# A change to a kernel

A Trainium2 kernel in Tile for eight cores. Each change is traced through the code before it is run; then its result is given, and at the end why.

## The inputs

From the reference program:

~~~python
D_MODEL = 1024
BATCH = 1
SEQ = 512
DEPTH = 1
N_MEM = 256
D_MIX = D_MODEL
POOL_WIDTH = D_MIX // 2
POOL_WINDOWS = (2, 4, 8, 16)
POOL_GROUPS = len(POOL_WINDOWS)
POOL_GROUP_DIM = POOL_WIDTH // POOL_GROUPS
SGU_WIDTH = D_MIX - POOL_WIDTH
SGU_HEADS = 4
SGU_HEAD_DIM = SGU_WIDTH // SGU_HEADS
CHUNK = 128
D_IN_PROJ = POOL_WIDTH + 2 * SGU_WIDTH
XATTN_HEADS = 4
XATTN_HEAD_DIM = D_MODEL // XATTN_HEADS
D_FF = 2816
CONV_WIDTH = 3
EPS = 1e-6
ATTN_HEADS = 8
HEAD_DIM = 64
ATTN_WIDTH = ATTN_HEADS * HEAD_DIM
CONV_WIDTH_2 = D_MODEL - ATTN_WIDTH
CONV_KERNEL = 31
FFN_KERNEL = 3
BLOCK_Q = 128
IN_WIDTH = 3 * ATTN_WIDTH + 2 * CONV_WIDTH_2
_drawn_inputs = setup_float32
def setup_float32(seed=0):
    out = dict(first_inputs(seed))
    for name, value in second_inputs(seed + 1).items():
        if name != "x":
            out[name + "_2"] = value
    return out
def setup_float32(seed=0):
    import zlib
    import numpy as np
    out = dict(_drawn_inputs(seed))
    spreads = {}
    factors = {'sgu_g': 3.735,
     'sgu_b': 2.856,
     'norm_xattn_g': 8.0,
     'mem_norm_g': 7.955,
     'conv_b': 4.377,
     'norm1_g_2': 5.606,
     'q_norm_g_2': 8.0,
     'k_norm_g_2': 8.0,
     'conv_dw_b_2': 8.0,
     'conv_ln_g_2': 24.484,
     'conv_ln_b_2': 47.431,
     'norm2_g_2': 5.4,
     'ffn_dw_b_2': 31.167,
     'norm_ffn_g': 3.893}
    for name, (base, spread) in spreads.items():
        noise = np.random.default_rng([zlib.crc32(name.encode()), seed]).standard_normal(out[name].shape)
        drawn = base * np.exp(spread * noise) if base else spread * noise
        out[name] = __import__('jax').numpy.asarray(drawn.astype(out[name].dtype))
    for name, factor in factors.items():
        out[name] = (out[name] * factor).astype(out[name].dtype)
    return out
def setup_inputs():
    return {k: jnp.asarray(v).astype(jnp.bfloat16) for k, v in setup_float32(0).items()}
~~~

## The kernel

This version passes the check below. Parts that the changes do not touch are left out, as marked.

~~~python
import numpy as np
import ml_dtypes
import concourse.bass as bass
from concourse import mybir
BF = mybir.dt.bfloat16
F16 = mybir.dt.float16
F32 = mybir.dt.float32
I32 = mybir.dt.int32
A = mybir.ActivationFunctionType
O = mybir.AluOpType
AX = mybir.AxisListType
G = [list(range(8))]
EPS = 1e-6
C8 = ("core_a", "core_b", "hbm")
def input_shard_spec():
    return {
        "wk": (None, None, C8),
        "wv": (None, None, C8),
        "w_down": (None, C8, None),
        "w_down_2": (None, C8, None),
    }
def _tables():
    core = np.zeros((8, 257), np.float32)
    for c in range(8):
        core[c, 0] = 0.0 if c == 0 else 1.0
        t = np.arange(64) + 64 * c
        for g, w in enumerate((2, 4, 8, 16)):
            core[c, 1 + 64 * g:65 + 64 * g] = 1.0 / np.minimum(t + 1, w)
    m = np.zeros((2, 64, 128), np.float32)
    m[:, :, :64] = np.tril(np.ones((64, 64)))[None]
    m[1, :, 64:] = 1.0
    ident = np.eye(128, dtype=np.float32)
    negtri = -np.tril(np.ones((128, 128), np.float32))
    b = lambda v: v.astype(ml_dtypes.bfloat16)
    return core, b(m), b(np.concatenate([ident, negtri], 1))
def kernel(tc, ins, outs):
    nc = tc.nc
    out = outs[0]
    PE, V, S, P, Q = nc.tensor, nc.vector, nc.scalar, nc.gpsimd, nc.sync
# ... lines 40 to 42 left out
    d_sq = nc.inline_tensor(t_sq)
    with (
        tc.sbuf_pool(name="sb", bufs=1) as sb,
        tc.sbuf_pool(name="wk", bufs=2) as wk,
        tc.psum_pool(name="ps", bufs=8) as pp,
    ):
        r_kv = sb.tile([128, 8, 768], F16, name="r_kv")
        r_h = [sb.tile([128, 2048], F16, name=f"r_h{i}") for i in range(2)]
        r_rs = sb.tile([128, 8, 64], F32, name="r_rs")
        r_dn = [sb.tile([128, 8, 2, 64], F16, name=f"r_dn{i}") for i in range(4)]
        r_at = sb.tile([128, 8, 64], F16, name="r_at")
        allr = [r_kv, *r_h, r_rs, *r_dn, r_at]
        with tc.collective(replica_groups=G, shared_outs=[t[:] for t in allr], sems=26) as cc:
            sems = list(cc.sems)
            def gather(dst, src, pat=None):
                n = len(src.shape)
                f = " ".join("abcd"[: n - 1])
                pat = pat or f"R p {f} -> S p R {f}"
                sem = sems.pop()
                inc = cc.remote_dma_broadcast_einops(dst, src, remote_sem=sem, repeat=pat)
                cc.wait_inc(sem, inc, acquire=[dst])
            def alltoall(dst, src):
                n = len(src.shape)
                f = " ".join("abcd"[: n - 2])
                sem = sems.pop()
                inc = cc.remote_dma_broadcast_einops(
                    dst, src, remote_sem=sem, rearrange=f"R p S {f} -> S p R {f}")
                cc.wait_inc(sem, inc, acquire=[dst])
            _body(tc, nc, ins, out, sb, wk, pp, gather, alltoall, d_core, d_mask, d_sq,
                  r_kv, r_h, r_rs, r_dn, r_at)
def _body(tc, nc, ins, out, sb, wk, pp, gather, alltoall, d_core, d_mask, d_sq,
          r_kv, r_h, r_rs, r_dn, r_at):
    rh2 = [t[:].rearrange("p (k r t) -> p k r t", r=8, k=4) for t in r_h]
    r_o = [t[0:64, :].bitcast(BF).rearrange("p (r f) -> p r f", r=8) for t in r_h] + \
          [r_kv[0:64].rearrange("p r f -> p (r f)")[:, 2048 * i:2048 * i + 2048].bitcast(BF).rearrange("p (r f) -> p r f", r=8)
           for i in range(2)]
    PE, V, S, P, Q = nc.tensor, nc.vector, nc.scalar, nc.gpsimd, nc.sync
    def psum(shape, dt=F32):
        return pp.tile(shape, dt, name="bank", tag="bank")
    def mm(o, l, r, s, e, **k):
        PE.matmul(o, lhsT=l, rhs=r, start=s, stop=e, **k)
    p1cm = tc.sbuf_pool(name="p1", bufs=1)
    p1 = p1cm.__enter__()
# ... lines 86 to 89 left out
    w_in = [sb.tile([128, 8, 512], BF, name=f"w_in{i}") for i in range(3)]
    w_v, w_p, w_u = w_in
    def load_in(eng, i):
        c = (1024, 0, 512)[i]
        for h in range(2):
            eng.dma_start(out=w_in[i][:, 4 * h:4 * h + 4, :],
                          in_=ins["w_in"][0, 512 * h:512 * h + 512, c:c + 512].rearrange("(k p) f -> p k f", p=128))
    va = sb.tile([32, 128], BF, name="va")
    sqt = sb.tile([128, 256], BF, name="sqt")
    S.dma_start(out=sqt[:], in_=d_sq[:, :])
    for i, n in enumerate(["norm_mix_g", "mem_norm_g", "norm_xattn_g"]):
        S.dma_start(out=va[8 * i:8 * i + 8, :], in_=rows(ins[n][0]))
    S.dma_start(out=va[24:28, :], in_=rows(ins["sgu_g"][0]))
    S.dma_start(out=va[28:32, :], in_=rows(ins["pool_scale"][0]))
    load_in(S, 0)
    xa = p1.tile([128, 1024], BF, name="xa")
    xh = p1.tile([16, 1024], BF, name="xh")
# ... lines 107 to 110 left out
    load_in(S, 2)
    identb = sqt[:, 0:128]
    ppid = P.partition_id()
    ppar = ppid % 2
    core = p1.tile([128, 257], F32, name="core")
    P.dma_start(out=core[:], in_=d_core[bass.ds(ppid, 1), :].broadcast_to([128, 257]))
    swt = p1.tile([64, 4, 128], BF, name="swt")
    sw = ins["sgu_w"][0]
    P.dma_start(out=swt[:, :, 0:64], in_=sw[:, bass.ds(ppar * 64, 64), bass.ds(ppar * 64, 64)].rearrange("h t s -> t h s"))
    P.dma_start(out=swt[:, :, 64:128], in_=sw[:, bass.ds(ppar * 64, 64), bass.ds((1 - ppar) * 64, 64)].rearrange("h t s -> t h s"))
    mskt = p1.tile([64, 128], BF, name="mskt")
    P.dma_start(out=mskt[:], in_=d_mask[bass.ds(ppar, 1), :, :].rearrange("o t s -> (o t) s"))
    sgb = p1.tile([128, 4, 64], BF, name="sgb")
    P.dma_start(out=sgb[:], in_=ins["sgu_b"][0:1, :, bass.ds(ppar * 64, 64)].broadcast_to([128, 4, 64]))
    pw = p1.tile([128, 4, 128], BF, name="pw")
    P.dma_start(out=pw[:], in_=ins["pool_w"][0].rearrange("g c d -> c g d"))
    va1 = sb.tile([34, 128], BF, name="va1")
    V.memset(va1[:], 0.0)
    vb = sb.tile([33, 128], BF, name="vb")
    V.memset(vb[:], 0.0)
    cv = p1.tile([4, 3, 384], BF, name="cv")
# ... lines 132 to 148 left out
    ]
    def some(n):
        for _ in range(n):
            o, i = small.pop(0)
            Q.dma_start(out=o, in_=i)
    memt = p1.tile([128, 2, 1024], BF, name="memt")
    Q.dma_start(out=memt[:], in_=ins["mem"][0].rearrange("(b p) f -> p b f", p=128))
    w_k = p1.tile([128, 8, 128], BF, name="w_k")
    Q.dma_start(out=w_k[:], in_=ins["wk"][0].rearrange("(k p) f -> p k f", p=128))
    w_v2 = p1.tile([128, 8, 128], BF, name="w_v2")
    Q.dma_start(out=w_v2[:], in_=ins["wv"][0].rearrange("(k p) f -> p k f", p=128))
    some(2)
    def big(n, tag=None):
        w = sb.tile([128, 8, 1024], BF, name=n, tag=tag or n)
        for i in range(2):
            Q.dma_start(out=w[:, 4 * i:4 * i + 4, :],
                        in_=ins[n][0, 512 * i:512 * i + 512, :].rearrange("(k p) f -> p k f", p=128))
            some(3)
        return w
# ... lines 168 to 171 left out
    for i in range(2):
        w = sb.tile([128, 4, 1024], BF, name=f"wo{i}", tag=f"w_in{i}")
        Q.dma_start(out=w[:], in_=ins["wo"][0, 512 * i:512 * i + 512, :].rearrange("(k p) f -> p k f", p=128))
        w_o.append(w)
    def load_up(up, i):
        if i == 0:
            wt_ = sb.tile([128, 2, 8, 352], BF, name="wu0", tag="w_out")
            wu = [wt_[:, g] for g in range(2)]
        else:
            wu = [sb.tile([128, 8, 352], BF, name=f"wu{i}{g}", tag=f"w_in{g}") for g in range(2)]
            for t in wu:
                after_ag(t[0:1, 0, 0:1])
            wu = [t[:] for t in wu]
        for g in range(2):
            Q.dma_start(out=wu[g], in_=ins[up][0, :, bass.ds(pid * 352 + g * 2816, 352)].rearrange("(k p) f -> p k f", p=128))
        return wu
    def load_dn(dn, i):
        wd = sb.tile([128, 3, 1024], BF, name=f"wd{i}", tag=["w_in2", "wd1"][i])
        after_ag(wd[0:1, 0, 0:1])
        Q.dma_start(out=wd[:, 0:2, :], in_=ins[dn][0, 0:256, :].rearrange("(k p) f -> p k f", p=128))
        Q.dma_start(out=wd[0:96, 2, :], in_=ins[dn][0, 256:352, :])
        return wd
    def after_ag(ap):
        V.tensor_copy(ap, r_rs[0:1, 0, 0:1])
    wu1 = load_up("w_up", 0)
    identh = sb.tile([128, 128], F16, name="identh")
    identf = sb.tile([128, 128], F32, name="identf")
    V.tensor_copy(identh[:], identb)
    V.tensor_copy(identf[:], identb)
    ntri = sb.tile([128, 128], F16, name="ntri")
    nones = sb.tile([128, 128], F16, name="nones")
    V.tensor_copy(ntri[:], sqt[:, 128:256])
    V.memset(nones[:], -1.0)
    nident = sb.tile([128, 128], F16, name="nident")
    V.tensor_scalar(out=nident[:], in0=identb, scalar1=-1.0, scalar2=None, op0=O.mult)
    onesf = sb.tile([128, 128], F32, name="onesf")
    V.memset(onesf[:], 1.0)
    onesb = sb.tile([128, 128], BF, name="onesb")
    V.memset(onesb[:], 1.0)
    onesh = sb.tile([128, 128], F16, name="onesh")
    V.memset(onesh[:], 1.0)
    def mm_(o, l, r, s, e):
        return PE.matmul(o, lhsT=l, rhs=r, start=s, stop=e)
    def warm(n):
        t = psum([128, 512])
        for i in range(n):
            tc.keep_in_program_order(mm_(t[:], onesb[:], wz[:], True, True))
    wz = p1.tile([128, 512], BF, name="wz")
    V.memset(wz[:], 0.0)
    warm(9)
    pva = psum([128, 32], BF)
    PE.transpose(pva[:], va[:], identb[0:32, 0:32])
    ga = sb.tile([128, 32], F32, name="ga")
    V.tensor_copy(ga[:], pva[:])
    g_mix, g_mem, g_xa = (ga[:, 8 * i:8 * i + 8] for i in range(3))
    sgu_g, pscale = ga[:, 24:28], ga[:, 28:32]
    def rsqrt(dst, src, shape, scale, eps=EPS):
        n = shape[-1] if len(shape) == 2 else None
        m = wk.tile(shape, F32, name="rs_m")
        V.tensor_scalar(out=m[:], in0=src, scalar1=scale, scalar2=eps, op0=O.mult, op1=O.add)
        y = wk.tile(shape, F32, name="rs_y")
        ii = wk.tile(shape, I32, name="rs_i")
        V.tensor_scalar(out=ii[:], in0=m[:].bitcast(I32), scalar1=1, scalar2=None, op0=O.arith_shift_right)
        V.tensor_scalar(out=y[:].bitcast(I32), in0=ii[:], scalar1=-1.0, scalar2=float(0x5f3759df), op0=O.mult, op1=O.add)
        a = wk.tile(shape, F32, name="rs_a")
        for it in range(2):
            V.tensor_tensor(a[:], y[:], y[:], op=O.mult)
            V.scalar_tensor_tensor(out=a[:], in0=a[:], scalar=-0.5, in1=m[:], op0=O.mult, op1=O.mult)
            V.scalar_tensor_tensor(out=(dst if it == 1 else y[:]), in0=a[:], scalar=1.5, in1=y[:], op0=O.add, op1=O.mult)
    def bc(ap, n):
        return ap.unsqueeze(2).broadcast_to([ap.shape[0], ap.shape[1], n])
    def bcm(ap, k):
        return ap.unsqueeze(1).broadcast_to([ap.shape[0], k, ap.shape[1]])
    def pair(pool, name, n=64, dt=F32, tag=None):
        return [pool.tile([128, 4, n], dt, name=f"{name}{i}", tag=f"{tag or name}{i}") for i in range(2)]
    def table(func, after):
        t = wk.tile([1, 1], F32, name="tbl")
        S.activation(t[:], after[0:1, 0:1], func)
    def hsl(i):
        return slice(4 * i, 4 * i + 4)
    table(A.Gelu, onesf)
    junk = p1.tile([128, 1024], BF, name="junk")
    ssa = sb.tile([128, 2], F32, name="ssa")
    V.memset(ssa[:], 0.0)
    S.activation(junk[:], xa[:], A.Square, accum_out=ssa[:, 0:1])
    S.activation(junk[0:16, :], xh[:], A.Square, accum_out=ssa[0:16, 1:2])
    rsa = sb.tile([128, 2], F32, name="rsa")
    pxa = [psum([128, 4, 128], BF) for _ in range(2)]
    pxh = psum([128, 8, 16], BF)
    for k in range(8):
        PE.transpose(pxa[k // 4][:, k % 4, :], xa[:, 128 * k:128 * k + 128], identb)
    for k in range(8):
        PE.transpose(pxh[:, k, :], xh[:, 128 * k:128 * k + 128], identb[0:16, 0:16])
    warm(9)
    x32 = pair(p1, "x32", 144)
    xgh = pair(p1, "xgh", 144, F16)
    xgl = pair(p1, "xgl", 144, F16)
    for i in range(2):
        V.tensor_tensor(x32[i][:, :, 16:144], pxa[i][:], bc(g_mix[:, hsl(i)], 128), op=O.mult)
        V.tensor_tensor(x32[i][:, :, 0:16], pxh[:, hsl(i)], bc(g_mix[:, hsl(i)], 16), op=O.mult)
        S.copy(xgh[i][:], x32[i][:])
        V.tensor_tensor(xgl[i][:], x32[i][:], xgh[i][:], op=O.subtract)
    rsqrt(rsa[:], ssa[:], [128, 2], 1.0 / 1024)
    V.tensor_scalar(out=rsa[0:16, 1:2], in0=rsa[0:16, 1:2], scalar1=core[0:16, 0:1], scalar2=None, op0=O.mult)
    xT = pair(p1, "xT")
    for i in range(2):
        S.copy(xT[i][:], pxa[i][:, :, 0:64])
    XA = [(xgh[0], k) for k in range(4)] + [(xgl[0], k) for k in range(4)] + \
         [(xgh[1], 4 + k) for k in range(4)] + [(xgl[1], 4 + k) for k in range(4)]
# ... lines 281 to 283 left out
    vg = p1.tile([128, 512], F32, name="vg")
    S.activation(vg[:], pv[:], A.Gelu, scale=rsa[:, 0:1])
    st = sb.tile([128, 6], F32, name="st")
    V.bn_stats(st[:], vg[:])
    mv = sb.tile([128, 2], F32, name="mv")
    V.bn_aggr(mv[:], st[:])
    rv = sb.tile([128, 1], F32, name="rv")
    rsqrt(rv[:], mv[:, 1:2], [128, 1], 1.0)
    nmv = sb.tile([128, 1], F32, name="nmv")
    V.scalar_tensor_tensor(out=nmv[:], in0=mv[:, 0:1], scalar=-1.0, in1=rv[:], op0=O.mult, op1=O.mult)
    vh = p1.tile([128, 512], F16, name="vh")
    vl = p1.tile([128, 512], F16, name="vl")
    S.activation(vh[:], vg[:], A.Identity, scale=rv[:, 0:1], bias=nmv[:, 0:1])
    V.tensor_scalar(out=vg[:], in0=vg[:], scalar1=rv[:, 0:1], scalar2=nmv[:, 0:1], op0=O.mult, op1=O.add)
    V.tensor_tensor(vl[:], vg[:], vh[:], op=O.subtract)
    dg = p1.tile([128, 80], F32, name="dg")
    V.tensor_scalar(out=dg[0:64, 16:80], in0=identf[0:64, 0:64], scalar1=rsa[0:64, 0:1], scalar2=None, op0=O.mult)
    V.tensor_scalar(out=dg[0:16, 0:16], in0=identf[0:16, 0:16], scalar1=rsa[0:16, 1:2], scalar2=None, op0=O.mult)
# ... lines 302 to 304 left out
    rb = p1.tile([128, 80], F32, name="rb")
# ... lines 306 to 310 left out
    swT = p1.tile([128, 4, 64], BF, name="swT")
# ... lines 312 to 320 left out
    wk32 = p1.tile([128, 8, 128], F32, name="wk32")
    wkh = p1.tile([128, 8, 128], F16, name="wkh")
    wkl = p1.tile([128, 8, 128], F16, name="wkl")
    wvg = p1.tile([128, 8, 128], F16, name="wvg")
# ... lines 325 to 328 left out
    ssm = sb.tile([128, 2], F32, name="ssm")
    for b in range(2):
        tc.keep_in_program_order(S.activation(junk[:], memt[:, b, :], A.Square, accum_out=ssm[:, b:b + 1]))
    rsm = sb.tile([128, 2], F32, name="rsm")
# ... lines 333 to 339 left out
    p32 = p1.tile([128, 4, 80], F32, name="p32")
    V.tensor_tensor(p32[:], ppp[:], bcm(rb[:], 4), op=O.mult)
    s2 = p1.tile([128, 4, 80], F32, name="s2")
    s4 = p1.tile([128, 4, 80], F32, name="s4")
    s8 = p1.tile([128, 4, 80], F32, name="s8")
# ... lines 345 to 347 left out
    d32 = p1.tile([128, 4, 64], F32, name="d32")
# ... lines 349 to 355 left out
    dh = p1.tile([128, 4, 64], F16, name="dh")
    dl = p1.tile([128, 4, 64], F16, name="dl")
    S.copy(dh[:], d32[:])
    V.tensor_tensor(dl[:], d32[:], dh[:], op=O.subtract)
    u32 = p1.tile([128, 4, 64], F32, name="u32")
# ... lines 361 to 364 left out
    dgm = p1.tile([128, 2, 128], F32, name="dgm")
    prm = psum([128, 2, 128])
    for b in range(2):
        V.tensor_scalar(out=dgm[:, b], in0=identf[:], scalar1=rsm[:, b:b + 1], scalar2=None, op0=O.mult)
        mm(prm[:, b], onesf[:], dgm[:, b], True, True)
    rmb = p1.tile([128, 256], F32, name="rmb")
    V.tensor_copy(rmb[:], prm[:].rearrange("p b t -> p (b t)"))
    s_kv = p1.tile([128, 768], F16, name="s_kv")
# ... lines 373 to 388 left out
    z32 = p1.tile([128, 4, 64], F32, name="z32")
# ... lines 390 to 393 left out
    yl = pair(p1, "yl", 64, F16)
    def split(hi, lo, src):
        S.copy(hi[:], src[:])
        V.tensor_tensor(lo[:], src[:], hi[:], op=O.subtract)
# ... lines 398 to 400 left out
    split(yh[1], yl[1], y32[1])
    def wsel(w, k):
        return w[k // 4][:, k % 4, :] if isinstance(w, list) else w[:, k, :]
    def proj(w, *acts):
        ps = [psum([128, 4, 64]) for _ in range(2)]
        for kh in range(2):
            for m in range(8):
                for ai, act in enumerate(acts):
                    for k in range(4):
                        mm(ps[m // 4][:, m % 4, :], wsel(w, 4 * kh + k)[:, 128 * m:128 * m + 128], act[kh][:, k, :],
                           kh == 0 and m % 4 == 0 and ai == 0 and k == 0, kh == 1 and ai == len(acts) - 1 and k == 3,
                           skip_group_check=True)
        return ps
    def sumsq(h32, pool_, name):
        q = pair(wk, "sq", 64, BF)
        ps = psum([128, 64])
        for i in range(2):
            S.activation(q[i][:], h32[i][:], A.Square)
            for k in range(4):
                mm(ps[:], onesb[:], q[i][:, k, :], i == 0 and k == 0, i == 1 and k == 3)
        return ps
    k32 = p1.tile([128, 256], F32, name="k32")
    V.tensor_tensor(k32[:], pk[:], rmb[:], op=O.mult)
    S.copy(s_kv[:, 0:256], k32[:])
    V.tensor_tensor(s_kv[:, 256:512], k32[:], s_kv[:, 0:256], op=O.subtract)
    gather(r_kv[:], s_kv[:])
    ph = proj(w_out, yh, yl)
    h1 = pair(p1, "h1")
    t32 = pair(p1, "t32", tag="x32")
    ah = pair(p1, "ah", 64, F16)
    al = pair(p1, "al", 64, F16)
    for i in range(2):
        V.tensor_tensor(h1[i][:], ph[i][:], xT[i][:], op=O.add)
        V.tensor_tensor(t32[i][:], h1[i][:], bc(g_xa[:, hsl(i)], 64), op=O.mult)
        split(ah[i], al[i], t32[i])
    pva1 = psum([128, 34], BF)
    PE.transpose(pva1[:], va1[:], identb[0:34, 0:34])
    ga1 = sb.tile([128, 34], F32, name="ga1")
    V.tensor_copy(ga1[:], pva1[:])
    g_ffn, g_fin, g_n1, g_n2 = (ga1[:, 8 * i:8 * i + 8] for i in range(4))
    gq, gk = ga1[0:64, 32:33], ga1[0:64, 33:34]
    pvb = psum([128, 34], BF)
    PE.transpose(pvb[:, 0:33], vb[:], identb[0:33, 0:33])
    gb = sb.tile([128, 33], F32, name="gb")
    V.tensor_copy(gb[:], pvb[:, 0:33])
    W = (128, 128, 96)
    pcv = psum([128, 9, 4], BF)
    for g in range(3):
        for j in range(3):
            PE.transpose(pcv[:, 3 * g + j, :], cv[:, g, 128 * j:128 * j + 128], identb[0:4, 0:4])
    gc = sb.tile([128, 9, 4], F32, name="gc")
    V.tensor_copy(gc[:], pcv[:])
    pss = sumsq(h1, p1, "h1")
    pq = proj(w_q, ah, al)
    rq = p1.tile([128, 64], F32, name="rq")
    rsqrt(rq[:], pss[:], [128, 64], 1.0 / 1024)
    q32 = pair(p1, "q32")
    qh = pair(p1, "qh", 64, F16)
    ql = pair(p1, "ql", 64, F16)
    for i in range(2):
        V.scalar_tensor_tensor(out=q32[i][:], in0=pq[i][:], scalar=1.0 / 16, in1=bcm(rq[:], 4), op0=O.mult, op1=O.mult)
        split(qh[i], ql[i], q32[i])
    nmx = sb.tile([128, 2], F32, name="nmx")
    sme = sb.tile([128, 2], F32, name="sme")
    rse = sb.tile([128, 2], F32, name="rse")
    e16 = [p1.tile([128, 256], F16, name=f"e16{i}") for i in range(2)]
    prT = [p1.tile([128, 2, 128], F16, name=f"prT{i}") for i in range(2)]
    oh = pair(p1, "oh", 64, F16)
    pscs = [psum([128, 256]) for _ in range(2)]
    for hp in range(2):
        for hh in range(2):
# ... lines 472 to 474 left out
            for d in range(2):
                kt = 2 * h + d
                for qa, ko in ((qh, 0), (qh, 256), (ql, 0)):
                    mm(o_, qa[hp][:, kt % 4, :], r_kv[:, kt, ko:ko + 256], n == 0, n == 5)
                    n += 1
    for hp in range(2):
        c = slice(hp, hp + 1)
        V.tensor_reduce(nmx[:, c], pscs[hp][:], axis=AX.X, op=O.max, negate=True)
        S.activation(e16[hp][:], pscs[hp][:], A.Exp, bias=nmx[:, c], accum_out=sme[:, c])
    for hp in range(2):
        c = slice(hp, hp + 1)
        V.reciprocal(rse[:, c], sme[:, c])
        V.tensor_scalar(out=e16[hp][:], in0=e16[hp][:], scalar1=rse[:, c], scalar2=None, op0=O.mult)
# ... lines 488 to 506 left out
    p2cm = tc.sbuf_pool(name="p2", bufs=1, reuse_waits="tile")
    p2 = p2cm.__enter__()
    def send_h(i, h32, g):
        for hf in range(2):
            s = p2.tile([128, 4, 64], F16, name=f"s_h{i}{hf}")
            V.tensor_tensor(s[:], h32[hf][:], bc(g[:, hsl(hf)], 64), op=O.mult)
            gather(rh2[hf], s[:], "R p k t -> S p k R t")
        ps = sumsq(h32, p2, f"x{i}")
        s_rs = p2.tile([128, 64], F32, name=f"s_rs{i}")
        rsqrt(s_rs[:], ps[:], [128, 64], 1.0 / 1024)
        gather(r_rs[:], s_rs[:])
    hs = [p2.tile([128, 514], F16, name=f"hs{i}") for i in range(4)]
    for t in hs:
        P.memset(t[:, 0:2], 0.0)
    def ffn(i, wu, wd, first, done):
# ... lines 522 to 524 left out
        for j in range(3):
# ... lines 526 to 533 left out
            for g in range(2 if first else 1):
                h_ = hs[(2 * j + g) % 4]
                V.tensor_tensor(h_[0:w, 2:514], pu_[g][0:w, :], rbc[0:w], op=O.mult)
                ps = psum([128, 512])
                for k in range(3):
                    mm(ps[0:w, :], dgc[0:w, ((g if first else 2) * 3 + j) * 3 + k, 0:w], h_[0:w, k:k + 512], k == 0, k == 2)
                pc.append(ps)
            sg = wk.tile([128, 512], F16, name="sg")
            a_ = p2.tile([128, 512], F16, name=f"act{j}")
            S.activation(sg[0:w], pc[0][0:w, :], A.Silu, bias=gc[0:w, (0 if first else 6) + j, 3:4])
            if first:
                V.scalar_tensor_tensor(out=a_[0:w], in0=pc[1][0:w, :], scalar=gc[0:w, 3 + j, 3:4], in1=sg[0:w],
                                       op0=O.add, op1=O.mult)
            else:
                gr = wk.tile([128, 512], F32, name="gr")
                V.tensor_tensor(gr[0:w], sg[0:w], rbc[0:w], op=O.mult)
                V.tensor_tensor(a_[0:w], pu_[1][0:w, :], gr[0:w], op=O.mult)
            act.append(a_)
        for pc_ in range(4):
            sd = p2.tile([128, 8, 2, 64], F16, name=f"s_dn{pc_}")
            for m in range(2):
                mt = 2 * pc_ + m
                ps = psum([128, 8, 64])
                for j in range(3):
                    w = W[j]
                    mm(ps[:], wd[0:w, j, 128 * mt:128 * mt + 128], act[j][0:w], j == 0, j == 2)
                if m % 2:
                    V.tensor_copy(sd[:, :, m, :], ps[:])
                else:
                    S.copy(sd[:, :, m, :], ps[:])
            alltoall(r_dn[pc_][:], sd[:])
        for pc_ in range(4):
            done(pc_, r_dn[pc_])
    send_h(0, h2, g_ffn)
    dgc = sb.tile([128, 27, 128], BF, name="dgc")
    for g in range(3):
        for j in range(3):
            w = W[j]
            for k in range(3):
                V.tensor_scalar(out=dgc[0:w, (g * 3 + j) * 3 + k, 0:w], in0=sqt[0:w, 0:w],
                                scalar1=gc[0:w, 3 * g + j, k:k + 1], scalar2=None, op0=O.mult)
    wd1 = load_dn("w_down", 0)
    w_i2 = sb.tile([128, 8, 5, 64], BF, name="w_i2")
    after_ag(w_i2[0:1, 0, 0, 0:1])
    for g in range(5):
        Q.dma_start(out=w_i2[:, :, g, :], in_=ins["w_in_2"][0, :, bass.ds(pid * 64 + g * 512, 64)].rearrange("(k p) f -> p k f", p=128))
    w_o2 = sb.tile([128, 8, 1024], BF, name="w_o2", tag="wq")
    after_ag(w_o2[0:1, 0, 0:1])
    Q.dma_start(out=w_o2[0:64], in_=ins["w_out_2"][0, 0:512, :].rearrange("(k p) f -> p k f", p=64))
    Q.dma_start(out=w_o2[64:128], in_=ins["w_out_2"][0, 512:1024, :].rearrange("(k p) f -> p k f", p=64))
    wu2 = load_up("w_up_2", 1)
    id2 = sb.tile([128, 64], BF, name="id2")
    V.tensor_tensor(id2[:], sqt[:, 0:64], sqt[:, 64:128], op=O.add)
    dgd = sb.tile([128, 16, 64], BF, name="dgd")
    for j in range(16):
        (V, P)[j % 2].tensor_scalar(out=dgd[:, j, :], in0=id2[:], scalar1=gb[:, j:j + 1], scalar2=None, op0=O.mult)
    wd2 = load_dn("w_down_2", 1)
    res = [psum([128, 4, 64]) for _ in range(2)]
    def reduce1(pc_, rd):
        for r in range(8):
            mm(res[pc_ // 2][:, 2 * (pc_ % 2):2 * (pc_ % 2) + 2, :], identh[:], rd[:, r], r == 0, r == 7, skip_group_check=True)
    ffn(0, wu1, wd1, True, reduce1)
    h3 = pair(p2, "h3")
    gg = sb.tile([128, 8], F32, name="gg")
# ... lines 598 to 601 left out
    for i in range(2):
        V.tensor_tensor(h3[i][:], res[i][:], h2[i][:], op=O.add)
        s = p2.tile([128, 4, 64], F16, name=f"s_h1{i}")
        V.tensor_tensor(s[:], h3[i][:], bc(gg[:, hsl(i)], 64), op=O.mult)
        gather(rh2[i], s[:], "R p k t -> S p k R t")
    for i in range(2):
        V.tensor_tensor(hg[i][:], h3[i][:], bc(g_fin[:, hsl(i)], 64), op=O.mult)
        for j, t in enumerate((h3, hg)):
            for d in range(2):
                S.activation(q2[j][i][:, :, 64 * d:64 * d + 64], t[i][:], A.Square)
            for k in range(4):
                mm(pcl[:, j:j + 1], q2[j][i][:, k, :], onesb[:, 0:1], i == 0 and j == 0 and k == 0, i == 1 and k == 3,
                   skip_group_check=True)
    am = p2.tile([128, 1], F32, name="am")
    V.tensor_scalar(out=am[:], in0=pcl[:, 0:1], scalar1=1.0 / 1024, scalar2=EPS, op0=O.mult, op1=O.add)
    V.tensor_scalar(out=am[:], in0=am[:], scalar1=EPS * 1024, scalar2=None, op0=O.mult)
    V.tensor_tensor(am[:], am[:], pcl[:, 1:2], op=O.add)
    s_rs = p2.tile([128, 64], F32, name="s_rs1")
    V.memset(s_rs[:], 0.0)
    rsqrt(s_rs[:, 0:1], am[:], [128, 1], 1.0 / 1024, 0.0)
    gather(r_rs[:], s_rs[:])
    pf = sumsq(h3, p2, "h3")
    rf = p2.tile([128, 64], F32, name="rf")
    rsqrt(rf[:], pf[:], [128, 64], 1.0 / 1024)
    x2 = pair(p2, "x2")
    for i in range(2):
        V.tensor_tensor(x2[i][:], hg[i][:], bcm(rf[:], 4), op=O.mult)
    rcol = p2.tile([128, 4], F32, name="rcol")
    V.tensor_copy(rcol[0:64, :], r_rs[0:64, 0::2, 0])
    V.tensor_copy(rcol[64:128, :], r_rs[64:128, 1::2, 0])
    qk = p2.tile([128, 4, 2, 64], F32, name="qk")
    vt = p2.tile([128, 4, 64], F16, name="vt")
    sgm = p2.tile([128, 4, 64], F32, name="sgm")
    cc2 = p2.tile([128, 4, 2, 64], F16, name="cc2")
    for b in range(4):
        ps = psum([128, 5, 64])
        for k in range(8):
            mm(ps[:], r_h[k // 4][:, 512 * (k % 4) + 128 * b:512 * (k % 4) + 128 * b + 128], w_i2[:, k], k == 0, k == 7)
        S.activation(sgm[:, b], ps[:, 4, :], A.Sigmoid, scale=rcol[:, b:b + 1])
        V.tensor_scalar(out=qk[:, b], in0=ps[:, 0:2, :], scalar1=rcol[:, b:b + 1], scalar2=None, op0=O.mult)
        V.tensor_scalar(out=vt[:, b], in0=ps[:, 2, :], scalar1=rcol[:, b:b + 1], scalar2=None, op0=O.mult)
        V.scalar_tensor_tensor(out=cc2[:, b, 0], in0=ps[:, 3, :], scalar=rcol[:, b:b + 1], in1=sgm[:, b], op0=O.mult, op1=O.mult)
        P.tensor_copy(cc2[:, b, 1], cc2[:, b, 0])
    sqk = p2.tile([128, 8, 64], F32, name="sqk")
    qk8 = qk[:].rearrange("p b t d -> p (b t) d")
    V.tensor_tensor(sqk[:], qk8, qk8, op=O.mult)
    ssq = p2.tile([128, 8], F32, name="ssq")
    V.tensor_reduce(ssq[:], sqk[:], axis=AX.X, op=O.add)
    rqk = p2.tile([128, 8], F32, name="rqk")
    rsqrt(rqk[:], ssq[:], [128, 8], 1.0 / 64)
    qkn = p2.tile([128, 8, 64], F16, name="qkn")
    V.tensor_tensor(qkn[:], qk8, bc(rqk[:], 64), op=O.mult)
    pqt = psum([64, 2, 4, 128], F16)
    for b in range(4):
        for t in range(2):
            PE.transpose(pqt[:, t, b, :], qkn[:, 2 * b + t, :], identh[:])
    qT = p2.tile([64, 512], F16, name="qT")
    kT = p2.tile([64, 512], F16, name="kT")
    V.tensor_scalar(out=qT[:], in0=pqt[:, 0].rearrange("p b t -> p (b t)"), scalar1=gq, scalar2=0.125, op0=O.mult, op1=O.mult)
    S.activation(kT[:], pqt[:, 1].rearrange("p b t -> p (b t)"), A.Copy, scale=gk)
    pct = psum([128, 4, 128], F16)
    for b in range(4):
        PE.transpose(pct[:, b, :], cc2[:, b].rearrange("p a d -> p (a d)"), identh[:])
    cpad = p2.tile([128, 544], F16, name="cpad")
    P.memset(cpad[:, 0:30], 0.0)
    P.memset(cpad[:, 540:544], 0.0)
    S.copy(cpad[0:64, 30:542], pct[0:64].rearrange("p b t -> p (b t)"))
    V.tensor_copy(cpad[64:128, 29:541], pct[64:128].rearrange("p b t -> p (b t)"))
    s_at = p2.tile([128, 8, 64], F16, name="s_at")
    pzs, sps, sls = [], [], []
    for j in range(4):
        n = 512 - 128 * j
        ps = psum([128, 512])
        mm(ps[:, 0:n], kT[:, 128 * j:128 * j + 128], qT[:, 128 * j:512], True, False, skip_group_check=True)
        sp = p2.tile([128, 512], F16, name=f"sp{j}")
        sf = wk.tile([128, 512], F32, name="sf")
        S.activation(sf[:, 0:n], ps[:, 0:n], A.Softplus)
        if n > 128:
            V.tensor_copy(sp[:, 128:n], sf[:, 128:n])
        P.affine_select(out=sp[:, 0:128], in_=sf[:, 0:128], pattern=[[1, 128]], base=0, channel_multiplier=-1,
                        compare_op=O.is_gt, fill=0.0)
        sl = p2.tile([128, 512], F16, name=f"sl{j}")
        V.tensor_tensor(sl[:, 0:n], sf[:, 0:n], sp[:, 0:n], op=O.subtract)
        pzs.append(ps)
        sps.append(sp)
        sls.append(sl)
    pat = psum([128, 512])
    wts = []
    for j in range(4):
        n = 512 - 128 * j
        mm(pzs[j][:, 0:n], ntri[:], sps[j][:, 0:n], False, False, skip_group_check=True)
        mm(pzs[j][:, 0:n], nident[:], sls[j][:, 0:n], False, j == 3, skip_group_check=True)
        for j2 in range(j + 1, 4):
            n2 = 512 - 128 * j2
            mm(pzs[j][:, 128 * (j2 - j):n], nones[:], sps[j2][:, 0:n2], False, j2 == 3, skip_group_check=True)
        wt = p2.tile([128, 512], F16, name=f"wt{j}")
        V.tensor_scalar(out=pzs[j][:, 0:128], in0=pzs[j][:, 0:128], scalar1=0.0, scalar2=None, op0=O.min)
        S.activation(wt[:, 0:n], pzs[j][:, 0:n], A.Exp)
        P.affine_select(out=wt[:, 0:128], in_=wt[:, 0:128], pattern=[[1, 128]], base=0, channel_multiplier=-1,
                        compare_op=O.is_gt, fill=0.0)
        wts.append(wt)
    for j in range(4):
        n = 512 - 128 * j
        mm(pat[0:64, 128 * j:512], vt[:, j, :], wts[j][:, 0:n], j == 0, j == 3, skip_group_check=True)
    S.copy(s_at[0:64], pat[0:64].rearrange("p (s t) -> p s t", s=8))
    pcv = psum([128, 512])
    for j in range(16):
        mm(pcv[64:128, :], dgd[:, j, :], cpad[:, 2 * j:2 * j + 512], j == 0, j == 15)
    S.activation(s_at[64:128], pcv[64:128].rearrange("p (s t) -> p s t", s=8), A.Identity, bias=gb[64:128, 16:17])
    alltoall(r_at[:], s_at[:])
    hi = slice(64, 128)
    pmn = psum([128, 64])
    for r in range(8):
        mm(pmn[hi, :], onesh[hi, 0:64], r_at[hi, r, :], r == 0, r == 7)
    mean = p2.tile([128, 64], F32, name="mean")
    V.tensor_scalar(out=mean[hi], in0=pmn[hi], scalar1=1.0 / 512, scalar2=None, op0=O.mult)
    xc = p2.tile([128, 8, 64], F32, name="xc")
    V.tensor_tensor(xc[hi], r_at[hi], bcm(mean[hi], 8), op=O.subtract)
    xq = p2.tile([128, 8, 64], BF, name="xq")
    S.activation(xq[hi], xc[hi], A.Square)
    pvr = psum([128, 64])
    for r in range(8):
        mm(pvr[hi, :], onesb[hi, 0:64], xq[hi, r, :], r == 0, r == 7)
    rl = p2.tile([128, 64], F32, name="rl")
    m_ = p2.tile([128, 64], F32, name="m_")
    V.memset(m_[0:64], 1.0)
    V.tensor_copy(m_[hi], pvr[hi])
    rsqrt(rl[:], m_[:], [128, 64], 1.0 / 512)
    V.tensor_tensor(xc[hi], xc[hi], bcm(rl[hi], 8), op=O.mult)
    for r in range(8):
        S.activation(r_at[hi, r, :], xc[hi, r, :], A.Silu, scale=gb[hi, 17 + r:18 + r], bias=gb[hi, 25 + r:26 + r])
    px = proj(w_o2, [r_at[:, hsl(i)] for i in range(2)])
    x3 = pair(p2, "x3")
    x3h = pair(p2, "x3h", 64, F16)
    for i in range(2):
        V.tensor_tensor(x3[i][:], px[i][:], x2[i][:], op=O.add)
        P.tensor_copy(x3h[i][:], x3[i][:])
    send_h(2, x3, g_n2)
    def finish(pc_, rd):
        pt = psum([64, 2, 128])
        for m in range(2):
            mt = 2 * pc_ + m
            for r in range(8):
                mm(pt[:, m, :], rd[:, r, m, :], identh[:], r == 0, False)
            mm(pt[:, m, :], x3h[mt // 4][:, mt % 4, :], identh[:], False, True)
        s_o = p2.tile([64, 256], BF, name=f"s_o{pc_}")
        V.tensor_copy(s_o[:], pt[:].rearrange("p m f -> p (m f)"))
        gather(r_o[pc_], s_o[:])
        (Q, S)[pc_ % 2].dma_start(out=out[0, :, 256 * pc_:256 * pc_ + 256].rearrange("(r p) f -> p r f", p=64), in_=r_o[pc_])
    ffn(2, wu2, wd2, False, finish)
    p2cm.__exit__(None, None, None)
~~~

## The check

Each version is built for the chip and then run in the instruction-level simulator with its race detector on. The run must end, and the outputs must be finite and agree with the reference within bounds. A version can fail by a data race, a semaphore race, a deadlock, NaN or inf, wrong values, a read of memory that it has not written, or a refusal by the build. The simulator fills memory that was never written with NaN and refuses most reads of bytes that still belong to an earlier tile. Tile gives a tile its slot at its first write; tiles of one tag take their slots in the order in which the code first writes them, while other ready work may be reordered; a deadlock over slots is found when the kernel is built.

## Change 1, to the kernel above

~~~diff
--- before.py
+++ after.py
@@ -50,9 +50,10 @@
         r_h = [sb.tile([128, 2048], F16, name=f"r_h{i}") for i in range(2)]
         r_rs = sb.tile([128, 8, 64], F32, name="r_rs")
         r_dn = [sb.tile([128, 8, 2, 64], F16, name=f"r_dn{i}") for i in range(4)]
-        r_at = sb.tile([128, 8, 64], F16, name="r_at")
-        allr = [r_kv, *r_h, r_rs, *r_dn, r_at]
-        with tc.collective(replica_groups=G, shared_outs=[t[:] for t in allr], sems=26) as cc:
+        r_at = sb.tile([64, 8, 64], F16, name="r_at")
+        r_cv = sb.tile([128, 8, 64], F16, name="r_cv")
+        allr = [r_kv, *r_h, r_rs, *r_dn, r_at, r_cv]
+        with tc.collective(replica_groups=G, shared_outs=[t[64:128] if t is r_cv else t[:] for t in allr], sems=26) as cc:
             sems = list(cc.sems)
             def gather(dst, src, pat=None):
                 n = len(src.shape)
@@ -69,9 +70,9 @@
                     dst, src, remote_sem=sem, rearrange=f"R p S {f} -> S p R {f}")
                 cc.wait_inc(sem, inc, acquire=[dst])
             _body(tc, nc, ins, out, sb, wk, pp, gather, alltoall, d_core, d_mask, d_sq,
-                  r_kv, r_h, r_rs, r_dn, r_at)
+                  r_kv, r_h, r_rs, r_dn, r_at, r_cv)
 def _body(tc, nc, ins, out, sb, wk, pp, gather, alltoall, d_core, d_mask, d_sq,
-          r_kv, r_h, r_rs, r_dn, r_at):
+          r_kv, r_h, r_rs, r_dn, r_at, r_cv):
     rh2 = [t[:].rearrange("p (k r t) -> p k r t", r=8, k=4) for t in r_h]
     r_o = [t[0:64, :].bitcast(BF).rearrange("p (r f) -> p r f", r=8) for t in r_h] + \
           [r_kv[0:64].rearrange("p r f -> p (r f)")[:, 2048 * i:2048 * i + 2048].bitcast(BF).rearrange("p (r f) -> p r f", r=8)
@@ -245,8 +246,8 @@
     def pair(pool, name, n=64, dt=F32, tag=None):
         return [pool.tile([128, 4, n], dt, name=f"{name}{i}", tag=f"{tag or name}{i}") for i in range(2)]
     def table(func, after):
-        t = wk.tile([1, 1], F32, name="tbl")
-        S.activation(t[:], after[0:1, 0:1], func)
+        t = wk.tile([128, 1], F32, name="tbl")
+        S.activation(t[0:after.shape[0]], after[:, 0:1], func)
     def hsl(i):
         return slice(4 * i, 4 * i + 4)
     table(A.Gelu, onesf)
@@ -438,11 +439,15 @@
     ga1 = sb.tile([128, 34], F32, name="ga1")
     V.tensor_copy(ga1[:], pva1[:])
     g_ffn, g_fin, g_n1, g_n2 = (ga1[:, 8 * i:8 * i + 8] for i in range(4))
-    gq, gk = ga1[0:64, 32:33], ga1[0:64, 33:34]
+    gqk = sb.tile([64, 1], F32, name="gqk")
+    V.tensor_tensor(gqk[:], ga1[0:64, 32:33], ga1[0:64, 33:34], op=O.mult)
+    gqk = gqk[:, 0:1]
     pvb = psum([128, 34], BF)
     PE.transpose(pvb[:, 0:33], vb[:], identb[0:33, 0:33])
     gb = sb.tile([128, 33], F32, name="gb")
     V.tensor_copy(gb[:], pvb[:, 0:33])
+    lnh = sb.tile([128, 16], F32, name="lnh")
+    V.tensor_scalar(out=lnh[:], in0=gb[:, 17:33], scalar1=0.5, scalar2=None, op0=O.mult)
     W = (128, 128, 96)
     pcv = psum([128, 9, 4], BF)
     for g in range(3):
@@ -570,8 +575,9 @@
         for j in range(3):
             w = W[j]
             for k in range(3):
-                V.tensor_scalar(out=dgc[0:w, (g * 3 + j) * 3 + k, 0:w], in0=sqt[0:w, 0:w],
-                                scalar1=gc[0:w, 3 * g + j, k:k + 1], scalar2=None, op0=O.mult)
+                tc.keep_in_program_order((V, V, P)[j].tensor_scalar(
+                    out=dgc[0:w, (g * 3 + j) * 3 + k, 0:w], in0=sqt[0:w, 0:w],
+                    scalar1=gc[0:w, 3 * g + j, k:k + 1], scalar2=None, op0=O.mult))
     wd1 = load_dn("w_down", 0)
     w_i2 = sb.tile([128, 8, 5, 64], BF, name="w_i2")
     after_ag(w_i2[0:1, 0, 0, 0:1])
@@ -586,7 +592,7 @@
     V.tensor_tensor(id2[:], sqt[:, 0:64], sqt[:, 64:128], op=O.add)
     dgd = sb.tile([128, 16, 64], BF, name="dgd")
     for j in range(16):
-        (V, P)[j % 2].tensor_scalar(out=dgd[:, j, :], in0=id2[:], scalar1=gb[:, j:j + 1], scalar2=None, op0=O.mult)
+        tc.keep_in_program_order(P.tensor_scalar(out=dgd[:, j, :], in0=id2[:], scalar1=gb[:, j:j + 1], scalar2=None, op0=O.mult))
     wd2 = load_dn("w_down_2", 1)
     res = [psum([128, 4, 64]) for _ in range(2)]
     def reduce1(pc_, rd):
@@ -618,6 +624,7 @@
     V.tensor_tensor(am[:], am[:], pcl[:, 1:2], op=O.add)
     s_rs = p2.tile([128, 64], F32, name="s_rs1")
     V.memset(s_rs[:], 0.0)
+    V.tensor_scalar(out=s_rs[:, 1:2], in0=am[:], scalar1=1.0 / 1024, scalar2=None, op0=O.mult)
     rsqrt(s_rs[:, 0:1], am[:], [128, 1], 1.0 / 1024, 0.0)
     gather(r_rs[:], s_rs[:])
     pf = sumsq(h3, p2, "h3")
@@ -626,65 +633,91 @@
     x2 = pair(p2, "x2")
     for i in range(2):
         V.tensor_tensor(x2[i][:], hg[i][:], bcm(rf[:], 4), op=O.mult)
-    rcol = p2.tile([128, 4], F32, name="rcol")
-    V.tensor_copy(rcol[0:64, :], r_rs[0:64, 0::2, 0])
-    V.tensor_copy(rcol[64:128, :], r_rs[64:128, 1::2, 0])
-    qk = p2.tile([128, 4, 2, 64], F32, name="qk")
+    rcol = p2.tile([128, 2, 4], F32, name="rcol")
+    for j in range(2):
+        for d in range(2):
+            V.tensor_copy(rcol[64 * d:64 * d + 64, j, :], r_rs[64 * d:64 * d + 64, d::2, j])
+    rhalf = p2.tile([128, 4], F32, name="rhalf")
+    V.tensor_scalar(out=rhalf[:], in0=rcol[:, 0, :], scalar1=0.5, scalar2=None, op0=O.mult)
+    def in2(g0, n):
+        ps = [psum([128, 2, n, 64]) for _ in range(2)]
+        for kh in range(2):
+            for b in range(4):
+                for k in range(4):
+                    mm(ps[b // 2][:, b % 2], r_h[kh][:, 512 * k + 128 * b:512 * k + 128 * b + 128],
+                       w_i2[:, 4 * kh + k, g0:g0 + n], kh == 0 and b % 2 == 0 and k == 0, kh == 1 and k == 3,
+                       skip_group_check=True)
+        return ps
+    pqk = in2(0, 2)
+    pvab = in2(2, 3)
+    sqk = [p2.tile([128, 4, 64], F32, name=f"sqk{i}") for i in range(2)]
+    ssq = p2.tile([128, 8], F32, name="ssq")
+    for i in range(2):
+        S.activation(sqk[i][:], pqk[i][:].rearrange("p b t d -> p (b t) d"), A.Square)
+        V.tensor_reduce(ssq[:, 4 * i:4 * i + 4], sqk[i][:], axis=AX.X, op=O.add)
+    ssm2 = p2.tile([128, 4, 2], F32, name="ssm2")
+    V.scalar_tensor_tensor(out=ssm2[:], in0=bc(rcol[:, 1, :], 2), scalar=64.0 * EPS,
+                           in1=ssq[:].rearrange("p (b t) -> p b t", t=2), op0=O.mult, op1=O.add)
+    rqk = p2.tile([128, 8], F32, name="rqk")
+    rsqrt(rqk[:], ssm2[:].rearrange("p b t -> p (b t)"), [128, 8], 1.0 / 64, 0.0)
+    qkn = [p2.tile([128, 4, 64], F16, name=f"qkn{i}") for i in range(2)]
+    for i in range(2):
+        V.tensor_tensor(qkn[i][:], pqk[i][:].rearrange("p b t d -> p (b t) d"), bc(rqk[:, 4 * i:4 * i + 4], 64), op=O.mult)
     vt = p2.tile([128, 4, 64], F16, name="vt")
-    sgm = p2.tile([128, 4, 64], F32, name="sgm")
-    cc2 = p2.tile([128, 4, 2, 64], F16, name="cc2")
-    for b in range(4):
-        ps = psum([128, 5, 64])
-        for k in range(8):
-            mm(ps[:], r_h[k // 4][:, 512 * (k % 4) + 128 * b:512 * (k % 4) + 128 * b + 128], w_i2[:, k], k == 0, k == 7)
-        S.activation(sgm[:, b], ps[:, 4, :], A.Sigmoid, scale=rcol[:, b:b + 1])
-        V.tensor_scalar(out=qk[:, b], in0=ps[:, 0:2, :], scalar1=rcol[:, b:b + 1], scalar2=None, op0=O.mult)
-        V.tensor_scalar(out=vt[:, b], in0=ps[:, 2, :], scalar1=rcol[:, b:b + 1], scalar2=None, op0=O.mult)
-        V.scalar_tensor_tensor(out=cc2[:, b, 0], in0=ps[:, 3, :], scalar=rcol[:, b:b + 1], in1=sgm[:, b], op0=O.mult, op1=O.mult)
-        P.tensor_copy(cc2[:, b, 1], cc2[:, b, 0])
-    sqk = p2.tile([128, 8, 64], F32, name="sqk")
-    qk8 = qk[:].rearrange("p b t d -> p (b t) d")
-    V.tensor_tensor(sqk[:], qk8, qk8, op=O.mult)
-    ssq = p2.tile([128, 8], F32, name="ssq")
-    V.tensor_reduce(ssq[:], sqk[:], axis=AX.X, op=O.add)
-    rqk = p2.tile([128, 8], F32, name="rqk")
-    rsqrt(rqk[:], ssq[:], [128, 8], 1.0 / 64)
-    qkn = p2.tile([128, 8, 64], F16, name="qkn")
-    V.tensor_tensor(qkn[:], qk8, bc(rqk[:], 64), op=O.mult)
-    pqt = psum([64, 2, 4, 128], F16)
+    th = [p2.tile([128, 2, 64], F32, name=f"th{i}") for i in range(2)]
+    cg = [p2.tile([128, 2, 64], F16, name=f"cg{i}") for i in range(2)]
+    for i in range(2):
+        for b in range(2):
+            S.activation(th[i][:, b], pvab[i][:, b, 2, :], A.Tanh, scale=rhalf[:, 2 * i + b:2 * i + b + 1])
+        V.scalar_tensor_tensor(out=th[i][:], in0=th[i][:], scalar=1.0, in1=pvab[i][:, :, 1, :], op0=O.add, op1=O.mult)
+        V.tensor_tensor(cg[i][:], th[i][:], bc(rhalf[:, 2 * i:2 * i + 2], 64), op=O.mult)
+    table(A.Softplus, th[1][:, 1])
+    for i in range(2):
+        V.tensor_tensor(vt[:, 2 * i:2 * i + 2], pvab[i][:, :, 0, :], bc(rcol[:, 0, 2 * i:2 * i + 2], 64), op=O.mult)
+    qT = p2.tile([64, 512], F16, name="qT")
+    kT = p2.tile([64, 512], F16, name="kT")
+    pqt = [psum([64, 4, 128], F16) for _ in range(2)]
     for b in range(4):
         for t in range(2):
-            PE.transpose(pqt[:, t, b, :], qkn[:, 2 * b + t, :], identh[:])
-    qT = p2.tile([64, 512], F16, name="qT")
-    kT = p2.tile([64, 512], F16, name="kT")
-    V.tensor_scalar(out=qT[:], in0=pqt[:, 0].rearrange("p b t -> p (b t)"), scalar1=gq, scalar2=0.125, op0=O.mult, op1=O.mult)
-    S.activation(kT[:], pqt[:, 1].rearrange("p b t -> p (b t)"), A.Copy, scale=gk)
+            PE.transpose(pqt[t][:, b, :], qkn[b // 2][:, 2 * (b % 2) + t, :], identh[:])
+    S.copy(kT[:], pqt[1][:].rearrange("p b t -> p (b t)"))
+    V.tensor_scalar(out=qT[:], in0=pqt[0][:].rearrange("p b t -> p (b t)"), scalar1=gqk, scalar2=0.125, op0=O.mult, op1=O.mult)
+    pzs, sps, sls = [], [], []
+    for j in range(4):
+        n = 512 - 128 * j
+        ps = psum([128, 512])
+        mm(ps[:, 0:n], kT[:, 128 * j:128 * j + 128], qT[:, 128 * j:512], True, False, skip_group_check=True)
+        pzs.append(ps)
     pct = psum([128, 4, 128], F16)
     for b in range(4):
-        PE.transpose(pct[:, b, :], cc2[:, b].rearrange("p a d -> p (a d)"), identh[:])
+        for d in range(2):
+            PE.transpose(pct[64 * d:64 * d + 64, b, :], cg[b // 2][:, b % 2, :], identh[:])
     cpad = p2.tile([128, 544], F16, name="cpad")
     P.memset(cpad[:, 0:30], 0.0)
     P.memset(cpad[:, 540:544], 0.0)
     S.copy(cpad[0:64, 30:542], pct[0:64].rearrange("p b t -> p (b t)"))
     V.tensor_copy(cpad[64:128, 29:541], pct[64:128].rearrange("p b t -> p (b t)"))
-    s_at = p2.tile([128, 8, 64], F16, name="s_at")
-    pzs, sps, sls = [], [], []
     for j in range(4):
         n = 512 - 128 * j
-        ps = psum([128, 512])
-        mm(ps[:, 0:n], kT[:, 128 * j:128 * j + 128], qT[:, 128 * j:512], True, False, skip_group_check=True)
         sp = p2.tile([128, 512], F16, name=f"sp{j}")
-        sf = wk.tile([128, 512], F32, name="sf")
-        S.activation(sf[:, 0:n], ps[:, 0:n], A.Softplus)
+        sf = p2.tile([128, 512], F32, name=f"sf{j}")
+        S.activation(sf[:, 0:n], pzs[j][:, 0:n], A.Softplus)
         if n > 128:
             V.tensor_copy(sp[:, 128:n], sf[:, 128:n])
         P.affine_select(out=sp[:, 0:128], in_=sf[:, 0:128], pattern=[[1, 128]], base=0, channel_multiplier=-1,
                         compare_op=O.is_gt, fill=0.0)
         sl = p2.tile([128, 512], F16, name=f"sl{j}")
         V.tensor_tensor(sl[:, 0:n], sf[:, 0:n], sp[:, 0:n], op=O.subtract)
-        pzs.append(ps)
         sps.append(sp)
         sls.append(sl)
+    table(A.Exp, sf[:])
+    pcv = psum([128, 512])
+    for j in range(16):
+        mm(pcv[64:128, :], dgd[:, j, :], cpad[:, 2 * j:2 * j + 512], j == 0, j == 15)
+    hi = slice(64, 128)
+    s_cv = p2.tile([128, 8, 64], F16, name="s_cv")
+    S.activation(s_cv[hi], pcv[hi].rearrange("p (s t) -> p s t", s=8), A.Identity, bias=gb[hi, 16:17])
+    alltoall(r_cv[hi], s_cv[hi])
     pat = psum([128, 512])
     wts = []
     for j in range(4):
@@ -703,20 +736,16 @@
     for j in range(4):
         n = 512 - 128 * j
         mm(pat[0:64, 128 * j:512], vt[:, j, :], wts[j][:, 0:n], j == 0, j == 3, skip_group_check=True)
-    S.copy(s_at[0:64], pat[0:64].rearrange("p (s t) -> p s t", s=8))
-    pcv = psum([128, 512])
-    for j in range(16):
-        mm(pcv[64:128, :], dgd[:, j, :], cpad[:, 2 * j:2 * j + 512], j == 0, j == 15)
-    S.activation(s_at[64:128], pcv[64:128].rearrange("p (s t) -> p s t", s=8), A.Identity, bias=gb[64:128, 16:17])
-    alltoall(r_at[:], s_at[:])
-    hi = slice(64, 128)
+    s_at = p2.tile([64, 8, 64], F16, name="s_at")
+    S.copy(s_at[:], pat[0:64].rearrange("p (s t) -> p s t", s=8))
+    alltoall(r_at[0:64], s_at[:])
     pmn = psum([128, 64])
     for r in range(8):
-        mm(pmn[hi, :], onesh[hi, 0:64], r_at[hi, r, :], r == 0, r == 7)
+        mm(pmn[hi, :], onesh[hi, 0:64], r_cv[hi, r, :], r == 0, r == 7)
     mean = p2.tile([128, 64], F32, name="mean")
     V.tensor_scalar(out=mean[hi], in0=pmn[hi], scalar1=1.0 / 512, scalar2=None, op0=O.mult)
     xc = p2.tile([128, 8, 64], F32, name="xc")
-    V.tensor_tensor(xc[hi], r_at[hi], bcm(mean[hi], 8), op=O.subtract)
+    V.tensor_tensor(xc[hi], r_cv[hi], bcm(mean[hi], 8), op=O.subtract)
     xq = p2.tile([128, 8, 64], BF, name="xq")
     S.activation(xq[hi], xc[hi], A.Square)
     pvr = psum([128, 64])
@@ -728,9 +757,19 @@
     V.tensor_copy(m_[hi], pvr[hi])
     rsqrt(rl[:], m_[:], [128, 64], 1.0 / 512)
     V.tensor_tensor(xc[hi], xc[hi], bcm(rl[hi], 8), op=O.mult)
-    for r in range(8):
-        S.activation(r_at[hi, r, :], xc[hi, r, :], A.Silu, scale=gb[hi, 17 + r:18 + r], bias=gb[hi, 25 + r:26 + r])
-    px = proj(w_o2, [r_at[:, hsl(i)] for i in range(2)])
+    V.tensor_tensor(xc[hi], xc[hi], bc(lnh[hi, 0:8], 64), op=O.mult)
+    V.tensor_tensor(xc[hi], xc[hi], bc(lnh[hi, 8:16], 64), op=O.add)
+    tl = p2.tile([128, 8, 64], F32, name="tl")
+    S.activation(tl[hi], xc[hi], A.Tanh)
+    cvn = p2.tile([128, 8, 64], F16, name="cvn")
+    V.scalar_tensor_tensor(out=cvn[hi], in0=tl[hi], scalar=1.0, in1=xc[hi], op0=O.add, op1=O.mult)
+    table(A.Silu, tl[hi, 0])
+    px = [psum([128, 4, 64]) for _ in range(2)]
+    for pl, src in ((hi, cvn), (slice(0, 64), r_at)):
+        for m in range(8):
+            for r in range(8):
+                mm(px[m // 4][:, m % 4, :], w_o2[pl, r, 128 * m:128 * m + 128], src[pl, r, :],
+                   src is cvn and m % 4 == 0 and r == 0, src is r_at and r == 7, skip_group_check=True)
     x3 = pair(p2, "x3")
     x3h = pair(p2, "x3h", 64, F16)
     for i in range(2):
~~~

### Trace

1. Hunks in order.
 - `r_at` becomes `[64,8,64]`; `r_cv` `[128,8,64]` F16 is added, with only `t[64:128]` shared; `_body` takes it.
 - `table` uses a `[128,1]` tile and all partitions of `after`.
 - `gqk` = gq·gk; `lnh` = half of `gb[:,17:33]`.
 - `dgc` moves its j=2 ops to P and `dgd` moves wholly to P, both kept in program order.
 - `s_rs[:,1]` carries `am/1024`; `rcol` gains a second column set; `rhalf` is new.
 - `in2` fills `pqk` and `pvab`, two banks each; square, norm, Tanh gate, `cg` and `vt` follow. `pqt` becomes two banks.
 - `pzs` matmuls move up; `pct` is transposed in two halves; `sf` goes to p2; the convolution and its `alltoall` precede attention.
 - `s_at` is 64 rows. Silu becomes Tanh with `tl`, `cvn`; `px` becomes half-K matmuls from `cvn` and `r_at`.

2. Semaphores. Is `sems=26` enough? Printed calls: `r_kv` 1; `send_h` 3 twice, 6; `ffn` 4 twice, 8; `h3` 2 plus `r_rs` 1; `r_at` 1; `finish` 4. That is 23, and `r_cv` makes 24. Each `sems.pop()` gives a distinct semaphore, so the two new waits cannot take each other's increments. Left-out lines in `ffn` and elsewhere are not counted.

3. Shared buffers across cores. `r_cv` and `r_at` are each received once, so neither has a later remote overwrite. `r_rs` and `r_h` are overwritten by `send_h(2, x3, g_n2)`. Could a fast core overwrite a peer that still reads? The sender's `x3` needs `px`, which needs every rank's `r_at`. A peer's `s_at` needs `vt` (all four b of `pvab`, and `rcol[:,0]`) and `qT`/`kT` (all of `pqk`, and `rcol[:,1]` through `ssm2`). So all `r_h` matmuls and all four `rcol` copies precede that peer's `r_at` send. The separate `r_cv` exchange is not needed for this order.

4. The second `r_rs` column. `V.memset(s_rs[:], 0.0)` precedes both writes; column 1 is `am/1024`, column 0 is rsqrt of `am/1024`. The copy for d=1, j=1 reads `r_rs[64:128, 1::2, 1]`: ranks 1,3,5,7, four values for `rcol[64:128,1,:]`. Token 128b+64d+t is rank 2b+d, as it should be.
 The old norm divided raw·r by sqrt(r²·raw²sum/64+EPS); dividing through by r gives raw/sqrt(sum/64+EPS/r²). With 1/r² = `rcol[:,1]`, `ssm2` = 64·EPS·(1/r²)+sum, then scale 1/64 and eps 0.0: equal. `ssq` index 4i+2b+t matches `(b t)`.

5. `in2` banks. `[128,2,3,64]` fp32 is 1536 bytes, within the 2 KiB bank. Trips: kh=0,b=0,k=0 has start on bank 0; b=1,k=0 has none; b=2,k=0 starts bank 1; kh=1,b=3,k=3 stops. Does b=1 add onto stale data? The Trainium skill's PSUM page says a starting matmul clears the bits of the whole bank on its quadrants, and a later matmul without it overwrites where the bit is clear. The b=1 columns are disjoint and follow the start, so they overwrite and then accumulate. `r_h[kh][:, 512*k+128*b...]` matches `(k r t)`.

6. Slots of tag `bank`, eight. First writes: `pqk` 2, `pvab` 2, `pqt` 2, `pzs` 4, `pct`, `pcv`, `pat`. By `pzs2`, `pqk` can be freed: its last readers are the `qkn` multiplies, ahead of `pqt`. At `pct`, up to 4 `pzs`, 2 `pvab` and 2 `pqt` are held. `pqt` ends with `kT`/`qT`; `pvab` ends with `th` and `vt`. None of those needs `pct`, so a slot comes free. `pcv` and `pat` take further freed ones. No cycle.

7. Gate. `pvab` groups are 0=v, 1=value, 2=gate. For i=1,b=1, `rhalf[:,3:4]` scales Tanh. (tanh+1)·value·r/2 equals r·value·sigmoid(r·gate). Each V instruction has at most one PSUM input: `th` with `pvab`, and `rcol` with `pvab`. `bc(rhalf[:, 2:4],64)` is `[128,2,64]`, the shape of `cg`.

8. `pct`. For d=1 the output is `pct[64:128,b,:]`, a 64×128 transpose of `cg`; both halves are written before `cpad` reads them. F16 runs of 128 are even and aligned, so the paired two-byte writes land correctly. Clearing bits loses nothing, because nothing accumulates there.

9. q/k gain. `gqk` multiplies q by gq·gk and k goes bare; each product keeps both gains. `gqk` is 64 partitions from 0, the same as `qT`.

10. P operations. `sqt`, `gc`, `id2`, `gb` and both outputs are SBUF, legal on GPSIMD. j=2 uses rows 0:96, the rows that `dgc[0:w]` later feeds. Kept program order agrees with data order: `id2` precedes the `dgd` ops.

11. `table`. `table(A.Exp, sf[:])` reads column 0 of the last `sf`, written for 0:128. `th[1][:,1]` is full. `tl[hi,0]` is `[64,64]`, so in is partitions 64:128 and out `t[0:64]`: equal counts at 32-aligned starts. The result is never read. Calls in left-out lines would now read all partitions of their tile; the printed lines cannot decide those.

12. Convolution send. `s_cv[hi]` alone is written and alone sent; `r_cv[hi]` is received and read at `pmn` and `xc`. No lower row of either is read. The lower `s_at` writes 64 rows and sends 64. The `r_cv` send depends on `pct`, `cpad`, `dgd` and not on attention, so its wait makes no cross-core cycle.

13. Silu. `lnh[hi,0:8]` is half scale, 8:16 half bias, matching the old 17+r and 25+r. With h=x/2, (tanh h+1)·h = x·sigmoid(x). `rl`, `m_` and `xc` are written over the rows read. The two SBUF inputs start at 64 in each V op.

14. `px`. Rows 64:128 of `w_o2` hold input rows 512+64r+p, paired with `cvn`; rows 0:64 pair with `r_at`. Start falls at m=0 and m=4 for `cvn` only; `r_at` adds. Do different row tiles write one bank at once? The TensorE writes come from rows 64:128 and 0:64, and the skill's PSUM page warns of exactly that collision. As written, `cvn` ends with m=7 in bank 1 and `r_at` starts with m=0 in bank 0; between writes from the two row tiles to either bank stand 32 matmuls to the other. Matmuls complete in program order per the TensorE page. A reordering that moves `r_at` m=0 up would narrow that distance, but all `cvn` matmuls become ready together and precede it in the code.

15. Space. `sf` adds 4 KiB net, `tl` 2, `cvn`, `s_cv`, `r_cv` 1 each; `qk` (2 KiB) goes and `cc2` shrinks to `cg`. Growth is about 6.5 KiB; the total cannot be formed from the printed lines.

16. Weighing: algebra, slots, semaphores and remote overwrites all close. The riskiest new access is the two-row-tile accumulation into `px`. The remaining doubt is the unseen `table` calls and the space total. The forecast is that the check is passed.

Verdict before the run: it passes the check (chance of passing: 79 in 100).

### Result

The version produced NaN or inf.

~~~text
concourse.bass_interp.WorkerFailure: Worker process crashed during simulation: 1 (exit code 1), 2 (exit code 1), 3 (exit code 1), 4 (exit code 1), 5 (exit code 1), 6 (exit code 1), 7 (exit code 1), 8 (exit code 1)
Worker 1 raised bass_rust.NonfiniteError: dt.float32@sf3_1708_set:[[512, 128], [1, 1]]_acted has 11 nonfinite elements, 8.59375%
(The other workers' errors are in this exception's `raised`, and on stderr.)
~~~

## Why change 1 failed

Another version passed the same check. Against the failing version:

~~~diff
--- before.py
+++ after.py
@@ -247,7 +247,7 @@
         return [pool.tile([128, 4, n], dt, name=f"{name}{i}", tag=f"{tag or name}{i}") for i in range(2)]
     def table(func, after):
         t = wk.tile([128, 1], F32, name="tbl")
-        S.activation(t[0:after.shape[0]], after[:, 0:1], func)
+        S.activation(t[0:after.shape[0]], after[:, 0:1], func, scale=0.0)
     def hsl(i):
         return slice(4 * i, 4 * i + 4)
     table(A.Gelu, onesf)
@@ -764,12 +764,16 @@
     cvn = p2.tile([128, 8, 64], F16, name="cvn")
     V.scalar_tensor_tensor(out=cvn[hi], in0=tl[hi], scalar=1.0, in1=xc[hi], op0=O.add, op1=O.mult)
     table(A.Silu, tl[hi, 0])
-    px = [psum([128, 4, 64]) for _ in range(2)]
-    for pl, src in ((hi, cvn), (slice(0, 64), r_at)):
+    def half_proj(pl, src):
+        ps = [psum([128, 4, 64]) for _ in range(2)]
         for m in range(8):
             for r in range(8):
-                mm(px[m // 4][:, m % 4, :], w_o2[pl, r, 128 * m:128 * m + 128], src[pl, r, :],
-                   src is cvn and m % 4 == 0 and r == 0, src is r_at and r == 7, skip_group_check=True)
+                mm(ps[m // 4][:, m % 4, :], w_o2[pl, r, 128 * m:128 * m + 128], src[pl, r, :], r == 0, r == 7)
+        return ps
+    pxc = half_proj(hi, cvn)
+    for i in range(2):
+        V.tensor_tensor(x2[i][:], pxc[i][:], x2[i][:], op=O.add)
+    px = half_proj(slice(0, 64), r_at)
     x3 = pair(p2, "x3")
     x3h = pair(p2, "x3h", 64, F16)
     for i in range(2):
~~~

The message reports the table preload `table(A.Exp, sf[:])`. With the new `S.activation(t[0:after.shape[0]], after[:, 0:1], func)` it applies Exp to column 0 of the last `sf`, on all 128 partitions. The pattern `[[512, 128], [1, 1]]` on `sf3` is exactly that operand; 8.59375% is 11 of 128.

`sf` holds the unmasked Softplus of the scores, which is about z for large z. fp32 Exp overflows above about 88.7. Normalised q and k have length about 8 each. If the undrawn gains are near 1 (not printed), the factors 8.0 on `q_norm_g_2` and `k_norm_g_2`, with 0.125, give 512·cos, a spread near 64 over 64 dimensions. About 8% of entries would then pass 88.7, close to the count seen.

The deciding rule, from the check and the message, is that a non-finite activation result fails even if nothing reads it. The passing kernel's printed Exp calls subtract a maximum, or clip with `op=O.min` on the diagonal block; its printed preload reads ones.

Adding `scale=0.0` makes the argument 0 and Exp 1. That removes the overflow, but of a value no printed line uses.

On a chip the inf would only land in the unread `tbl` tile, so only the checker objects.

The trace in hindsight. Step 11 went wrong. It reached `table(A.Exp, sf[:])`, checked that column 0 was written and that partition counts agreed, then closed with "The result is never read." It assumed that an unread result cannot fail, although the stated check covers non-finite values, and never asked how large `sf` is.

The printed code showed it: `sf` is Softplus straight from `pzs`, before `affine_select` masks anything. The gain factors of 8.0 on both q and k, which step 9 carried through as `gqk` without a magnitude, can push scores past the fp32 Exp limit. The later code clips the diagonal block of `pzs` at 0 before its own Exp.

Step 16 repeated the miss by leaving for `table` only a doubt about unseen calls. The recounts stand: 24 printed semaphore uses, 1536 bytes per `in2` bank, 6.5 KiB of growth, and 32 matmuls between the two row tiles' writes to either `px` bank.

To carry over. When a dummy activation that preloads a table is given live data, work out the range of that operand against the function's overflow limit. An activation result that nothing reads is still subject to this check's test for finite values.
